# A change to a kernel

A Trainium2 kernel in raw Bass. Each change is traced through the code before it is run; then its result is given, and at the end why.

## The inputs

From the reference program:

~~~python
D_MODEL = 1024
BATCH = 1
SEQ = 2048
DEPTH = 1
CHUNK = 64
N_MIXERS = 3
PLE_DIM = 256
D_FF = 4 * D_MODEL
NORM_EPS = 1e-6
SSM_GROUP = 16
SSM_GROUPS = D_MODEL // SSM_GROUP
SSM_STATE = 64
DT_MIN = 1e-3
DT_MAX = 1e-1
CONV_WIDTH = 3
FOX_HEAD_DIM = 64
FOX_HEADS = D_MODEL // FOX_HEAD_DIM
Q_BLOCK = 128
N_SSM_LAYERS = len(range(0, DEPTH, N_MIXERS))
N_CONV_LAYERS = len(range(1, DEPTH, N_MIXERS))
N_FOX_LAYERS = len(range(2, DEPTH, N_MIXERS))
D_MIX = D_MODEL
EPS = 1e-6
NEG = -1e30
ATT_HEAD_DIM = 64
D_ATT = D_MIX // 4
ATT_HEADS = D_ATT // ATT_HEAD_DIM
ATT_LEFT_CHUNKS = 8
ATT_BAND = (ATT_LEFT_CHUNKS + 1) * CHUNK
MAX_REL = 128
N_REL = 2 * MAX_REL + 1
D_ML = D_MIX // 2
ML_HEADS = 4
ML_HEAD_DIM = D_ML // ML_HEADS
ML_CONV = 4
D_CONV = D_MIX - D_ATT - D_ML
CONV_WIDTH_2 = 31
IN_SIZES = (D_ATT, D_ATT, D_ATT, D_ATT,
            D_ML, D_ML, D_ML, D_ML, D_ML,
            ML_HEADS, ML_HEADS,
            D_CONV, D_CONV, D_CONV)
def setup_inputs(seed=0):
    out = dict(first_inputs(seed))
    for name, value in second_inputs(seed + 1).items():
        if name != "x":
            out[name + "_2"] = value
    return out
def setup_inputs(seed=0):
    import zlib
    import numpy as np
    out = dict(_drawn_inputs(seed))
    spreads = {}
    factors = {'norm_ple': 2.747, 'ssm_lam_re': 8.0, 'ml_b_i_2': 5.173}
    for name, (base, spread) in spreads.items():
        noise = np.random.default_rng([zlib.crc32(name.encode()), seed]).standard_normal(out[name].shape)
        drawn = base * np.exp(spread * noise) if base else spread * noise
        out[name] = __import__('jax').numpy.asarray(drawn.astype(out[name].dtype))
    for name, factor in factors.items():
        out[name] = (out[name] * factor).astype(out[name].dtype)
    return out
~~~

## The kernel

This version passes the check below. Parts that the changes do not touch are left out, as marked.

~~~python
from contextlib import ExitStack
import concourse.bass as bass
from concourse import mybir
ALU = mybir.AluOpType
ACT = mybir.ActivationFunctionType
AX = mybir.AxisListType
F32 = mybir.dt.float32
F32R = mybir.dt.float32r
P = 128
SEQ = 2048
D = 1024
EPS = 1e-6
# ... lines 13 to 27 left out
    def sem(name):
        held.append(nc.alloc_semaphore(name))
        return held[-1]
# ... lines 31 to 33 left out
NP = 32
# ... lines 35 to 38 left out
QS = 2
NS = NP // QS
TB4 = 4
HALF = NP // 2
# ... lines 43 to 49 left out
    sb, ps, sem = tools(nc, ctx)
# ... lines 51 to 119 left out
            def square(i):
                piece, part = i // 4, i % 4
                act.wait_ge(ld_u[piece], 16)
                if i >= 2:
                    act.wait_ge(ss_mm, i - 1)
                gs = piece % 4 * 16 + part * 4
                act.activation(sq[:, i % 2].rearrange("p (g c) -> p g c", c=NCH), U[:, piece // 4, gs:gs + 4],
                               ACT.Square).then_inc(sq_done, 1)
# ... lines 128 to 347 left out
            def square(i):
                pe.wait_ge(sq_done, i + 1)
                for g in range(4):
                    last = pe.matmul(pst[:, i // 16], blk[:], sq[:, i % 2, g * NCH:(g + 1) * NCH],
                                     start=(i % 16 == 0 and g == 0), stop=(i % 16 == 15 and g == 3))
                last.then_inc(ss_mm, 1)
# ... lines 354 to 408 left out
def s5_states(nc, env, d, ctx):
    sb, ps, sem = tools(nc, ctx)
    U, Win, aT, xs = env["U"], env["Win"], env["aT"], env["xs"]
    SC, SU = 8, NCH // 8
    t1 = sb("s5_t1", [P, 2, NP, SU])
# ... lines 414 to 485 left out
            def first(then):
                js = slice(0, BY_DVE)
                then(dve.tensor_copy(ap_ps, ap[:, :, js]), False)
                then(dve.tensor_copy(at_ps, aT[:, :, js]))
                s5_feedout(dve, env, 0, env["ca0"], env["cat"], feed, 0).then_inc(fed, 1)
# ... lines 491 to 499 left out
    sb, ps, sem = tools(nc, ctx)
# ... lines 501 to 600 left out
    sb, ps, sem = tools(nc, ctx)
# ... lines 602 to 635 left out
TB = SEQ // NB
KD = D // P
F_GROUPS, F_TILES = 8, 4
N_GLU, N_MLP, N_PLE, N_FM, N_TM = 2 * KD, F_GROUPS * 2 * F_TILES, KD + 2, 20, 14
TILE_MLP = N_GLU
TILE_PLE = TILE_MLP + N_MLP
TILE_FM = TILE_PLE + N_PLE
TILE_TM = TILE_FM + N_FM
N_TILE = TILE_TM + N_TM
JOB_STAT1 = N_GLU
JOB_MLP = JOB_STAT1 + 1
JOB_STAT2 = JOB_MLP + F_GROUPS * (F_TILES + KD)
# ... lines 648 to 652 left out
TM_COLS = [256, 512, 512, 512]
TM_JOBS = [2, 4, 4, 4]
N_JOB = JOB_TM + sum(TM_JOBS)
N_COPY = N_JOB - JOB_FM
# ... lines 657 to 663 stand in the diff
GI_AT, TM_AT = N_FM, N_FM + 2
KINDS = ["c_b"] * 2 + ["c_a"] * 2 + ["silu"] * 4 + ["conv"] * 8 + ["copy"] * 4 + ["gi"] * 2
KINDS += ["tm"] * (TM_JOBS[0] + TM_JOBS[1]) + ["tm_sigmoid"] * TM_JOBS[2] + ["tm_silu"] * TM_JOBS[3]
BY_ACT = [k in ("c_b", "silu", "tm_sigmoid", "tm_silu") for k in KINDS]
before = lambda j, by_act: sum(b == by_act for b in BY_ACT[:j])
# ... lines 669 to 688 left out
N_XADD = KD + KD * F_GROUPS + KD
assert N_TILE % 2 == 0 and N_JOB % 4 == 0
def dense(nc, env, d, ctx):
    ctx.callback(env["held"].close)
    sb, ps, sem = tools(nc, ctx)
    ident, eps = env["ident"], env["eps"]
    halves = lambda v: v.rearrange("p (a b) -> p a b", a=2)
    X = sb("X", [P, KD, TB])
    x_at = nc.sbuf_base - KD * TB * 4
    Tt = sb("Tt", [P, KD, TB])
# ... lines 699 to 703 left out
    SQ0 = nc.alloc_sbuf_tensor_at("SQ0", [P, 2, TB], F32, offset=nc.sbuf_base - 2 * F_TILES * TB * 4)
    sb("w_pad", [P, WB])
    OPS_H = nc.alloc_sbuf_tensor_at("OPS_H", [P, N_OPS, TB // 2], F32R, offset=t_at)
    OPS_L = nc.alloc_sbuf_tensor_at("OPS_L", [P, N_OPS, TB // 2], F32R, offset=t_at + N_OPS * TB * 2)
    we_at = t_at + 2 * N_OPS * TB * 2
    WE = nc.alloc_sbuf_tensor_at("WE", [P, 3 * WB], F32, offset=we_at)
# ... lines 710 to 712 left out
    WR = [sb(f"WR{i}", [P, TB]) for i in range(2)]
    WH = [sb(f"WH{i}", [P, TB], F32R) for i in range(2)]
    WL = [sb(f"WL{i}", [P, TB], F32R) for i in range(2)]
    VS = sb("VS", [P, 4 * TB])
    TV = [VS[:, TB + i * (TB + TB // 2):TB + (i + 1) * (TB + TB // 2)] for i in range(2)]
    V = [halves(TV[i][:, TB // 2:]) for i in range(2)]
    SG = [halves(VS[:, 0:TB]), VS[:, TB:4 * TB].rearrange("p (a b) -> p a b", a=2)[:, :, 0:TB // 2]]
    RB = sb("RB", [P, TB])
# ... lines 721 to 723 left out
    CV = nc.alloc_sbuf_tensor_at("CV", [P, 2, TB], F32, offset=x_at + cu_n)
    MX = nc.alloc_sbuf_tensor_at("MX", [P, 2, M_TAPS - 1 + TB], F32, offset=x_at + cv_n + cu_n)
    gained_at = lambda k: Tt[:, 4 + k % 2]
    R1 = halves(Tt[:, 0])
# ... lines 728 to 734 stand in the diff
    c_w, c_b = sb("d_cw", [P, 2, C_TAPS]), sb("d_cb", [P, 2])
    gains = sb("gains", [P, 4, KD])
# ... lines 737 to 742 left out
    ps4 = [ps(f"ps_job{i}", [P, 2, TB // 2]) for i in range(4)]
    raw_loaded = [sem("raw_loaded0"), sem("raw_loaded1")]
    hi_done, raw_free = sem("w_hi_done"), sem("w_raw_free")
    job_done, sg_done, mix_done, xadd = sem("job_done"), sem("sg_done"), sem("mix_done"), sem("x_added")
    sq_done, acc_done, ln_done, r_done = sem("sq_done"), sem("acc_done"), sem("ln_done"), sem("r_done")
    t_done, ah_done, al_done, xfin = sem("t_done"), sem("ah_done"), sem("al_done"), sem("x_final")
# ... lines 749 to 761 stand in the diff
    rsT = sb("rsT", [P, TB // P])
    half = lambda n: slice(n * (TB // 2), (n + 1) * (TB // 2))
# ... lines 764 to 768 left out
    with nc.Block() as block:
        @block.sync
        def _(sp):
# ... lines 772 to 775 left out
            def load(w, tile, s, n):
                free, at = (w + 1, tile) if n == 0 else (sp.snap(w + 1), sp.snap(tile, min_val=0, max_val=N_TILE - 1))
                sp.wait_ge(raw_free, free)
                tile = bass.ds(at, 1)
                sp.dma_start(WR[s][:], d["wall"][tile].rearrange("o p n -> p (o n)")).then_inc(raw_loaded[s], 16)
            for s in range(2):
                load(s, s, s, 0)
            for tb in range(NB):
# ... lines 784 to 786 left out
                sp.dma_start(X[:], d["x_feat"][:, :, tok:tok + TB].rearrange("k p n -> p k n")).then_inc(ld_x, 16)
# ... lines 788 to 806 left out
        def _(act):
# ... lines 808 to 820 left out
            for tb in range(NB):
# ... lines 822 to 855 left out
                def last_norms():
# ... lines 857 to 860 left out
                    act.activation(V[1][:], V[1][:], ACT.Exp, scale=-0.5).then_inc(r_done, 1)
# ... lines 862 to 873 left out
                inverse_rms(JOB_STAT1, 1, halves(RB[:]))
                def group(fg, last):
                    w1 = w0 + fg * F_TILES + TILE_MLP // 2
                    g = fg + F_GROUPS * tb
                    jobs = job0 + fg * (F_TILES + KD)
                    def hi_op(i, name, src):
                        act.copy(OPS_H[:, op_at(name, i)], src).then_inc(fh_done, 1)
                    def hi_main(q):
                        act.wait_ge(ws_done, 16 * g + 4 * (q + 1))
                        whi(w1 + (F_TILES + q) // 2, q % 2)
                    def hi_sums(q):
# ... lines 885 to 945 stand in the diff
                    squared(3)
                with act.Fori(0, F_GROUPS - 1) as fg:
                    group(fg, False)
                group(F_GROUPS - 1, True)
# ... lines 950 to 952 left out
                for k in range(2):
                    act.copy(FH[:, k], Tt[:, k]).then_inc(ph_done, 1)
                act.preload_act_table_set("natural_log_exp_and_others")
                inverse_rms(JOB_STAT2, 2, halves(RB[:]))
# ... lines 957 to 970 left out
                def store_rows(i):
                    ks = X_PARTS[i]
# ... lines 973 to 983 left out
                def take(j):
                    src, fn = ps4[slot_of(j)][:], ACT.Sigmoid if KINDS[j] in ("c_b", "tm_sigmoid") else ACT.Silu
# ... lines 986 to 989 left out
                    elif BY_ACT[j]:
# ... lines 991 to 994 left out
                        for i, t in enumerate(tiles_of(g, n)):
                            step = act.activation(V[j % 2][:, i], src[:, i], fn, scale=rsT[:, t:t + 1])
# ... lines 997 to 1051 left out
        def _(pool):
            pool.memset(ones[:], 1.0 / D).then_inc(ones_set, 1)
            pool.sem_inc(raw_free, 2)
            pool.sem_inc(fl_done, 2)
            pool.sem_inc(wel_done, 1)
            pool.wait_ge(gh_done, 1)
            pool.tensor_tensor(gwl[:], gwr[:], gwh[:].bitcast(F32), ALU.subtract).then_inc(gl_done, 1)
            def lo(w, s, dst, src, raw):
                pool.wait_ge(hi_done, w + 1)
                pool.tensor_tensor(dst, raw, src.bitcast(F32), ALU.subtract).then_inc(raw_free, 1)
            def wlo(w, s):
                lo(w, s, WL[s][:], WH[s][:], WR[s][:])
            for s in range(2):
                wlo(s, s)
            for tb in range(NB):
                w0 = tb * N_TILE
                def lo_part(k):
                    pool.wait_ge(ah_done, 24 * tb + (16 + k + 1))
                    pool.wait_ge(t_done, 8 * tb + (k + 1))
                    pool.tensor_tensor(AL[:, k], gained_at(k), AH[:, k].bitcast(F32), ALU.subtract).then_inc(al_done, 1)
                with pool.Fori(0, N_GLU // 2) as b:
                    for s in range(2):
                        wlo(w0 + 2 * b + (s + 2), s)
                def group(fg):
# ... lines 1076 to 1085 stand in the diff
                    rows = lambda v: v.rearrange("p (a b) -> p a b", b=TB // 2)
# ... lines 1087 to 1125 stand in the diff
                    lo(w0 + (TILE_PLE + 2 + i), i, FL[:, 2 + i], FH[:, 2 + i], WR[i][:])
                for k in range(2):
                    pool.wait_ge(ph_done, 2 * tb + k + 1)
                    pool.tensor_tensor(FL[:, k], Tt[:, k], FH[:, k].bitcast(F32), ALU.subtract).then_inc(pl_done, 1)
                with pool.Fori(0, KD // 2) as b:
                    for s in range(2):
                        wlo(w0 + 2 * b + (TILE_PLE + 4 + s), s)
# ... lines 1133 to 1137 left out
                for i in range(N_TM):
                    g = 0 if i < 2 else (i + 2) // 4
                    c = (i if i < 2 else (i - 2) % 4) * P
                    lo(w0 + (TILE_TM + i), i % 2, GL[g % 2][:, :, c:c + P], GH[g % 2][:, :, c:c + P],
                       WR[i % 2][:].rearrange("p (k n) -> p k n", k=KD))
                if tb + 1 < NB:
                    for s in range(2):
                        wlo(w0 + (N_TILE + s), s)
                    for n in range(2):
                        for k in range(KD):
                            pool.wait_ge(yh_done, 16 * tb + 8 * n + k + 1)
                            pool.tensor_tensor(AL[:, k, half(n)], YR[:, k, half(n)], AH[:, k, half(n)].bitcast(F32),
                                               ALU.subtract).then_inc(yl_done, 1)
        @block.vector
        def _(dve):
# ... lines 1153 to 1158 stand in the diff
            dve.memset(mx_tail[:], 0.0).then_inc(mc, 1)
            dve.sem_inc(conv_out, 1)
            dve.wait_ge(tails_set, 1)
# ... lines 1162 to 1165 left out
            for tb in range(NB):
                job0 = tb * N_JOB
                def mix(job, base, m, s):
                    dve.wait_ge(sg_done, 16 * tb + base + m + 3)
                    dve.wait_ge(job_done, job0 + 2 * m + (job + 2))
                    dve.wait_ge(xadd, N_XADD * tb + m + (1 + (KD * F_GROUPS + KD if base else 0)))
                    if base == 0:
                        dve.wait_ge(st_out[s], 16 * N_STORE * tb + 16)
                    dve.tensor_tensor(V[s][:], ps4[(job + 2 * s + 1) % 4][:], SG[s][:], ALU.mult).then_inc(mix_done, 1)
                    dve.wait_ge(mix_done, 16 * tb + base + m + 3)
                    xm = X[:, bass.ds(m, 1), :].rearrange("p o (a n) -> p (o a) n", a=2)
                    dve.tensor_tensor(xm, xm, V[s][:], ALU.add).then_inc(xadd, 1)
                def scale_gate(m):
# ... lines 1179 to 1181 left out
                    dve.tensor_tensor(SG[m % 2][:], ps4[(JOB_PLE + 2 * m) % 4][:], halves(RB[:]), ALU.mult).then_inc(gsc_done, 1)
                def add_up(n, acc):
                    dve.wait_ge(sq_done, 32 * tb + (n + 1))
                    first = n % 8 == 0 if n < 16 else n < 18
# ... lines 1186 to 1202 left out
                def last_norms():
# ... lines 1204 to 1208 left out
                    dve.tensor_tensor(V[0][:], ps4[slot_of(3)][:], V[0][:], ALU.mult).then_inc(ms_done, 1)
                    dve.wait_ge(r_done, 4 * tb + 4)
                    dve.wait_ge(ms_done, tb + 1)
                    dve.tensor_tensor(halves(RB[:]), V[1][:], R1, ALU.mult).then_inc(rr_done, 1)
# ... lines 1213 to 1221 left out
                for k in range(KD - 2):
                    add_up(k, halves(RB[:]))
# ... lines 1224 to 1227 left out
                for k in range(KD - 2, KD):
                    add_up(k, halves(RB[:]))
                for k in range(KD - 2, KD):
                    lo_part(0, k)
# ... lines 1232 to 1316 stand in the diff
                        if last:
                            add_up(8 + 2 * q + i, halves(RB[:]))
                    def lows(k):
# ... lines 1320 to 1382 stand in the diff
                for m in range(KD):
                    if m == KD - 1:
                        for k in range(2):
# ... lines 1386 to 1397 left out
                def convolve(j, i):
# ... lines 1399 to 1402 left out
                    dve.tensor_tensor(halves(x[:, M_TAPS - 1:]), ps4[slot_of(j)][:], halves(RB[:]), ALU.mult).then_inc(copied, 1)
# ... lines 1404 to 1406 left out
                    for k in range(M_TAPS):
                        xk = halves(x[:, k:k + TB])
                        dve.wait_ge(mc, m0 + (k + 1))
                        if k == 0:
                            step = dve.tensor_scalar(out[:], xk, m_w[:, i, 0:1], m_b[:, i:i + 1], ALU.mult, ALU.add)
                        else:
                            step = dve.scalar_tensor_tensor(out[:], xk, m_w[:, i, k:k + 1], out[:], ALU.mult, ALU.add)
                        step.then_inc(conv_out if k == M_TAPS - 1 else mc, 1)
                    dve.tensor_copy(mx_tail[:, i], x[:, tail]).then_inc(mc, 1)
                def add_tap(n):
                    k, t = n // 2, n % 2
                    xk = CU[:, t, k:k + TB]
                    if k == 0:
                        dve.wait_ge(cu_done, CU_INC * tb + 3 * t + 3)
                        step = dve.tensor_scalar(CV[:, t], xk, c_w[:, t, 0:1], c_b[:, t:t + 1], ALU.mult, ALU.add)
                    else:
                        dve.wait_ge(tap, N_TAP * tb + (n - 1))
                        step = dve.scalar_tensor_tensor(CV[:, t], xk, c_w[:, t, k:k + 1], CV[:, t], ALU.mult, ALU.add)
                    step.then_inc(tap, 1)
                taps = 0
                for j in range(N_COPY):
                    if not BY_ACT[j]:
                        dve.wait_ge(job_done, job0 + (JOB_FM + j + 1))
                    src = ps4[slot_of(j)]
# ... lines 1431 to 1477 left out
        def _(pe):
# ... lines 1479 to 1533 left out
            for tb in range(NB):
# ... lines 1535 to 1555 left out
                def group(fg, first):
                    w1 = w0 + fg * (2 * F_TILES) + TILE_MLP
                    x1 = N_XADD * tb + KD * fg
                    g = fg + F_GROUPS * tb
                    def product_of(p, q, ks=(0, 1)):
                        w, b = RIGHT[p]
                        s, at = (q % 2, W_MAIN[w]) if w in W_MAIN else (None, W_SUM[w])
                        wh, wl = (WEH, WEL) if s is None else (WH[s], WL[s])
                        for i in ks:
                            cols, op = slice((2 * at + i) * P, (2 * at + i + 1) * P), op_at(b, i)
                            for n, (l, r) in enumerate(((wh, OPS_H), (wh, OPS_L), (wl, OPS_H))):
# ... lines 1567 to 1612 stand in the diff
                    if first:
                        pe.wait_ge(mix_done, 16 * tb + (KD - 1 + 2))
                        pe.wait_ge(sg_done, 16 * tb + (KD + 2))
                        two_by_passes([((JOB_MLP + f) % 4, *tile(f % 2), lambda f=f: pe.wait_ge(raw_free, w1 + (3 + f)))
# ... lines 1617 to 1620 left out
                    for f in range(2 if first else 0, F_TILES):
                        pe.wait_ge(raw_free, w1 + (f + 3))
                        pe.wait_ge(xadd, x1 + ((6 if f == 0 else KD) + 2))
                        if f == 0:
                            pe.wait_ge(p_read[5], 4 * g)
# ... lines 1626 to 1654 stand in the diff
                    group(fg, False)
                gate01 = [((JOB_PLE + 2 * m) % 4, *tile(m)) for m in range(2)]
                def gate_part(m, ks):
                    slot, wh, wl = gate01[m]
                    for n, t in enumerate(halves_of):
                        for k in ks:
                            if m == 0 and n == 0:
                                pe.wait_ge(al_done, 24 * tb + (8 + k + 1))
                            for i, (l, r) in enumerate(((wh(k), AH[:, k, t]), (wh(k), AL[:, k, t]), (wl(k), AH[:, k, t]))):
                                last = pe.matmul(ps4[slot][:, n], l, r, start=(k == 0 and i == 0), stop=(k == KD - 1 and i == 2))
                    return last
                for m in range(2):
                    pe.wait_ge(raw_free, w0 + (TILE_PLE + 3 + m))
                    pe.wait_ge(xadd, N_XADD * tb + (KD + KD * F_GROUPS + 2 * m))
# ... lines 1669 to 1687 left out
                def slot_read(j):
# ... lines 1689 to 1692 left out
                    elif j >= 4:
                        by_act = BY_ACT[j - 4]
                        done = before(j - 4, by_act) + 1
# ... lines 1696 to 1735 left out
A_HEADS, A_DIM = 4, 64
A_TILES = A_HEADS * A_DIM // P
QB = 128
N_QB = SEQ // QB
WIN = 512 + QB
# ... lines 1741 to 1757 left out
def attention(nc, env, d, ctx):
    sb, ps, sem = tools(nc, ctx)
# ... lines 1760 to 1762 left out
    env["wl"] = wl = env["weights"].enter_context(nc.sbuf_tensor("o_wl", [P, KD, D], F32R, side="right"))
# ... lines 1764 to 1790 left out
    s_done, b_done, n_done, e_done, t_done, p_done, pv_done, rc_done, zr_done, m_done, may_add = (
        sem(f"at_{n}") for n in ("s_done", "b_done", "n_done", "e_done", "t_done", "p_done", "pv_done", "rc_done", "zr_done",
                                 "m_done", "may_add"))
# ... lines 1794 to 1905 left out
            def copy(u, g):
                act.wait_ge(t_done, 2 * u + g + 1)
                if u >= 2:
                    act.wait_ge(pv_done, u - 1)
                nb = n_keys(u)
                act.copy(pT[:, u % 2, g, 0:nb], t_ps[:, 0:nb * QB].rearrange("p (t n) -> p t n", n=QB)).then_inc(p_done, 1)
# ... lines 1912 to 2080 left out
MC = 128
N_MC = SEQ // MC
M_SCALE = float(P) ** -0.5
M_W = M_HEADS * P
CW = P + 1
LG = 2
N_MIXED = KD
N_AM = KD - C_TILES
OT = P
# ... lines 2090 to 2092 left out
        sb, ps, sem = tools(nc, ctx)
# ... lines 2094 to 2099 left out
        self.ld, self.a_done, self.v_done, self.st, self.turned, self.tok_done = (
            sem(f"m_{n}") for n in ("ld_gates", "a_done", "v_done", "st_rows", "turned", "tok_done"))
# ... lines 2102 to 2117 left out
        a_done, v_done = self.a_done, self.v_done
# ... lines 2119 to 2128 left out
        n, v_done = [0], self.v_done
# ... lines 2130 to 2184 left out
def mlstm_chunks(nc, env, d, ctx):
# ... lines 2186 to 2190 left out
    sb, ps, sem = tools(nc, ctx)
    ident, eps, rows = env["ident"], env["eps"], env["rows"]
    H, R = M_HEADS, rows.n
# ... lines 2194 to 2197 left out
    ks = sb("m_ks", [P, 2, H, LG * MC])
# ... lines 2199 to 2228 left out
    S = {n: sem(f"m_{n}_done") for n in names}
# ... lines 2230 to 2459 left out
    sb, ps, sem = tools(nc, ctx)
# ... lines 2461 to 2572 left out
    glu, w1, w2 = a["ssm_w_glu"][0], a["mlp_w1"][0], a["mlp_w2"][0]
# ... lines 2574 to 2578 left out
    for fg in range(F_GROUPS):
# ... lines 2580 to 2647 left out
~~~

## The check

Each version is built for the chip and then run in the instruction-level simulator with its race detector on. The run must end, and the outputs must be finite and agree with the reference within bounds. A version can fail by a data race, a semaphore race, a deadlock, NaN or inf, wrong values, a read of memory that it has not written, or a refusal by the build. The simulator fills memory that was never written with NaN and refuses most reads of bytes that still belong to an earlier tile.

## Change 1, to the kernel above

~~~diff
--- before.py
+++ after.py
@@ -657,7 +657,7 @@
 N_OPS, WB = 14, 2 * P
 OP1 = {"T1": 0, "B11": 1}
 OP2 = {"T2": 0, "T4": 1, "T3": 2, "B21": 3, "B22": 4}
-F_OPS, F_SQ, F_T = 9, 5, 8
+F_HI, F_LO, F_B, F_SQ, F_T = 9, 6, 3, 5, 8
 RIGHT = {1: ("W11", "B11"), 2: ("W12", "B21"), 3: ("S4", "B22"), 4: ("W22", "T4"), 5: ("S1", "T1"), 6: ("S2", "T2"), 7: ("S3", "T3")}
 W_MAIN, W_SUM = {"W11": 0, "W12": 1, "S3": 2, "W22": 3}, {"S1": 0, "S2": 1, "S4": 2}
 C_B, C_A, C_Z, A_Z, M_QK, A_QK = (slice(*v) for v in ((0, 2), (2, 4), (4, 6), (6, 8), (8, 16), (16, 20)))
@@ -728,7 +728,7 @@
     X_PARTS = (slice(0, 3), slice(3, KD))
     assert cu_n <= 3 * TB * 4
     RB1, RB2 = Tt[:, KD - 2], Tt[:, KD - 1]
-    square_at = lambda n: halves(SQ0[:, n % 2]) if n < 8 else (SG[0], V[1])[n % 2] if n < 16 else halves(Tt[:, 2 + n % 2])
+    square_at = lambda n: halves(SQ0[:, n % 2]) if n < 8 else (SG[0], V[1])[n % 2][:] if n < 16 else halves(Tt[:, 2 + n % 2])
     ple = lambda F, m: (lambda k: F[:, 2 + m // 4, (2 * (m % 4) + k) * P:(2 * (m % 4) + k + 1) * P])
     cu_tail, mx_tail = sb("cu_tail", [P, 2, C_TAPS - 1]), sb("mx_tail", [P, 8, M_TAPS - 1])
     m_w, m_b = sb("d_mw", [P, 8, M_TAPS]), sb("d_mb", [P, 8])
@@ -749,13 +749,14 @@
     relu_done, v_done, fh_done, fl_done = sem("relu_done"), sem("v_done"), sem("fh_done"), sem("fl_done")
     tt_done, ws_done, weh_done, wel_done = sem("tt_done"), sem("ws_done"), sem("weh_done"), sem("wel_done")
     p_done = {p: sem(f"p{p}_done") for p in (1, 2, 3, 5, 6, 7)}
-    p_read = {p: sem(f"p{p}_read") for p in (1, 2, 3, 5, 6, 7)}
-    x1_done, xu_done, u3_done, own_done = (sem(n) for n in ("x1_done", "xu_done", "u3_done", "own_done"))
-    C1, U2, U3 = (TV[0][:, i * (TB // 2):(i + 1) * (TB // 2)] for i in range(3))
+    p_read = {p: sem(f"p{p}_read") for p in (2, 3, 5, 6, 7)}
+    bl_done, p1_added, u2_added = sem("bl_done"), sem("p1_added"), sem("u2_added")
+    c1_done, u_done, uc_done = sem("c1_done"), sem("u_done"), sem("uc_done")
+    C1, U2 = (TV[0][:, i * (TB // 2):(i + 1) * (TB // 2)] for i in range(2))
     def op_at(name, i):
         return 2 * i + OP1[name] if name in OP1 else 4 + 5 * i + OP2[name]
     def bank(p, q):
-        slot, n = {1: (1 + q % 2, 0), 5: (1, 1), 6: (3, 0), 3: (3, 1), 2: (2, 1), 7: (0, 0), 4: (0, 1)}[p]
+        slot, n = {1: (1 + q % 2, 0), 5: (1, 1), 6: (3, 0), 3: (3, 1), 2: (2, 1), 7: (0, 1), 4: (0, 0)}[p]
         return ps4[slot][:, n]
     ld_x, ld_y, ld_p, ld_g = sem("ld_x"), sem("ld_y"), sem("ld_p"), sem("ld_gains")
     yh_done, yl_done, scaled, rs_done = sem("yh_done"), sem("yl_done"), sem("scaled"), sem("rs_done")
@@ -885,61 +886,75 @@
                         act.wait_ge(ws_done, 16 * g + 4 * (q + 1))
                         act.wait_ge(p_done[3], 4 * g + q + 1)
                         act.copy(WEH[:], WE[:]).then_inc(weh_done, 1)
-                    def first_product(q):
+                    def square(f, n, v, dst):
+                        act.wait_ge(relu_done, F_SQ * g + n)
+                        act.activation(dst, v, ACT.Square).then_inc(v_done, 1)
+                    def keep_p1(q):
                         act.wait_ge(p_done[1], 4 * g + q + 1)
                         if q == 0:
-                            act.wait_ge(fl_done, F_OPS * g + (2 + 4))
-                        elif q == 1:
-                            act.wait_ge(own_done, g + 1)
+                            act.wait_ge(fl_done, F_LO * g + 5)
                         else:
-                            act.wait_ge(p_read[6], 4 * g + q)
-                            act.wait_ge(x1_done, 3 * g + q - 1)
-                        act.copy(C1, bank(1, q)).then_inc(p_read[1], 1)
+                            act.wait_ge(u_done, 4 * g + q)
+                        act.copy(C1, bank(1, q)).then_inc(c1_done, 1)
+                    def keep_u2(q):
+                        act.wait_ge(u2_added, 4 * g + q + 1)
+                        act.copy(U2, bank(6, q)).then_inc(uc_done, 1)
                     def squared(q):
                         for k in (2 * q, 2 * q + 1) if last else ():
                             squares(8 + k, k, KD * F_GROUPS + k + 1)
                             hi_part(1, k)
+                    act.wait_ge(p_read[6], 4 * g + 1)
+                    act.wait_ge(fl_done, F_LO * g + 2)
                     for f in range(2):
                         act.wait_ge(job_done, jobs + (JOB_MLP + f + 1))
                         whi(w1 + 1, f)
+                        square(f, f + 1, ps4[(JOB_MLP + f) % 4][:], V[f])
                         act.wait_ge(tt_done, F_T * g + f + 1)
                         act.copy(OPS_H[:, 2 * f:2 * f + 2].rearrange("p a b -> p (a b)"), TV[f][:, 0:TB]).then_inc(fh_done, 1)
                     act.wait_ge(job_done, jobs + (JOB_MLP + 3))
                     hi_main(0)
                     hi_sums(0)
+                    second, third = (ps4[(JOB_MLP + f) % 4] for f in (2, 3))
+                    square(2, 3, second[:], second[:])
                     act.wait_ge(v_done, F_SQ * g + 3)
-                    act.copy(OPS_H[:, 7:9], SG[0][:]).then_inc(fh_done, 1)
+                    act.copy(OPS_H[:, 7:9], second[:]).then_inc(fh_done, 1)
                     act.wait_ge(tt_done, F_T * g + 5)
                     act.copy(OPS_H[:, 4:7].rearrange("p a b -> p (a b)"), TV[0]).then_inc(fh_done, 1)
                     act.wait_ge(job_done, jobs + (JOB_MLP + 4))
                     hi_main(1)
+                    square(3, 4, third[:, 1], third[:, 1])
+                    act.wait_ge(v_done, F_SQ * g + 4)
+                    hi_op(1, "B22", third[:, 1])
+                    square(3, 5, third[:, 0], third[:, 0])
+                    act.wait_ge(v_done, F_SQ * g + 5)
+                    hi_op(1, "B21", third[:, 0])
                     act.wait_ge(tt_done, F_T * g + 6)
                     hi_op(1, "T2", TV[1][:, 0:TB // 2])
-                    act.wait_ge(v_done, F_SQ * g + 4)
-                    hi_op(1, "B22", SG[0][:, 1])
-                    first_product(0)
                     act.wait_ge(tt_done, F_T * g + 7)
                     hi_op(1, "T3", V[1][:, 1])
-                    act.wait_ge(v_done, F_SQ * g + 5)
-                    hi_op(1, "B21", SG[0][:, 0])
                     act.wait_ge(tt_done, F_T * g + 8)
                     hi_op(1, "T4", V[1][:, 0])
-                    first_product(1)
+                    keep_p1(0)
+                    keep_u2(0)
+                    keep_p1(1)
                     hi_sums(1)
                     act.wait_ge(job_done, jobs + (JOB_MLP + F_TILES + 2))
                     hi_main(2)
+                    keep_u2(1)
+                    hi_sums(2)
                     if last:
-                        act.wait_ge(fl_done, 2 + F_OPS * F_GROUPS * (tb + 1))
+                        act.wait_ge(fl_done, 2 + F_LO * F_GROUPS * (tb + 1))
                     squared(0)
-                    hi_sums(2)
                     act.wait_ge(job_done, jobs + (JOB_MLP + F_TILES + 4))
                     hi_main(3)
-                    first_product(2)
+                    keep_p1(2)
+                    keep_u2(2)
+                    hi_sums(3)
                     squared(1)
-                    hi_sums(3)
                     act.wait_ge(job_done, jobs + (JOB_MLP + F_TILES + 6))
                     whi(w1 + F_TILES, 0)
-                    first_product(3)
+                    keep_p1(3)
+                    keep_u2(3)
                     squared(2)
                     act.wait_ge(job_done, jobs + (JOB_MLP + F_TILES + 8))
                     whi(w1 + F_TILES, 1)
@@ -1076,10 +1091,19 @@
                     w1 = w0 + fg * (2 * F_TILES) + TILE_MLP
                     g = fg + F_GROUPS * tb
                     def lo_ops(n, at, src):
-                        pool.wait_ge(fh_done, F_OPS * g + n)
+                        pool.wait_ge(fh_done, F_HI * g + n)
                         pool.tensor_tensor(OPS_L[:, at], src, OPS_H[:, at].bitcast(F32), ALU.subtract).then_inc(fl_done, 1)
-                    def lo_op(n, name, src):
-                        lo_ops(n, op_at(name, 1), src)
+                    def weight_sums(q):
+                        w, n = WR[q % 2], 16 * g + 4 * q
+                        part = lambda i: slice(i * WB, (i + 1) * WB)
+                        pool.wait_ge(raw_loaded[q % 2], 16 * (tb * (N_TILE // 2) + fg * F_TILES + (TILE_MLP + F_TILES + q) // 2) + 16)
+                        pool.wait_ge(wel_done, 4 * g + q + 1)
+                        pool.tensor_tensor(WE[:, part(0)], w[:, part(2)], w[:, part(3)], ALU.add).then_inc(ws_done, 1)
+                        pool.wait_ge(ws_done, n + 1)
+                        pool.tensor_tensor(WE[:, part(1)], WE[:, part(0)], w[:, part(0)], ALU.subtract).then_inc(ws_done, 1)
+                        pool.tensor_tensor(w[:, part(2)], w[:, part(0)], w[:, part(2)], ALU.subtract).then_inc(ws_done, 1)
+                        pool.wait_ge(ws_done, n + 2)
+                        pool.tensor_tensor(WE[:, part(2)], w[:, part(1)], WE[:, part(1)], ALU.subtract).then_inc(ws_done, 1)
                     def lo_sums(q):
                         pool.wait_ge(weh_done, 4 * g + q + 1)
                         pool.tensor_tensor(WEL[:], WE[:], WEH[:].bitcast(F32), ALU.subtract).then_inc(wel_done, 1)
@@ -1087,39 +1111,24 @@
                     for f in range(2):
                         wlo(w1 + (f + 2), f)
                         lo_ops(f + 1, slice(2 * f, 2 * f + 2), rows(TV[f][:, 0:TB]))
+                    weight_sums(0)
                     wlo(w1 + F_TILES, 0)
                     lo_sums(0)
-                    lo_ops(3, slice(7, 9), SG[0][:])
+                    weight_sums(1)
                     lo_ops(4, slice(4, 7), rows(TV[0]))
                     wlo(w1 + (F_TILES + 1), 1)
-                    lo_op(5, "T2", TV[1][:, 0:TB // 2])
-                    lo_op(6, "B22", SG[0][:, 1])
-                    lo_op(7, "T3", V[1][:, 1])
-                    lo_op(8, "B21", SG[0][:, 0])
-                    lo_op(9, "T4", V[1][:, 0])
-                    def add_c1(q):
-                        pool.wait_ge(p_read[1], 4 * g + q + 1)
-                        pool.wait_ge(xadd, N_XADD * tb + KD * fg + (KD + 2))
-                        xm = X[:, 2 * q, half(0)]
-                        pool.tensor_tensor(xm, xm, C1, ALU.add).then_inc(x1_done, 1)
-                    def add_u2(q):
-                        pool.wait_ge(p_read[6], 4 * g + q + 1)
-                        pool.wait_ge(p_read[5], 4 * g + q + 1)
-                        xm = X[:, 2 * q, half(1)]
-                        pool.tensor_tensor(xm, xm, U2, ALU.add).then_inc(xu_done, 1)
+                    lo_ops(7, op_at("T2", 1), TV[1][:, 0:TB // 2])
+                    lo_ops(8, op_at("T3", 1), V[1][:, 1])
+                    lo_ops(9, op_at("T4", 1), V[1][:, 0])
                     lo_sums(1)
-                    add_c1(1)
+                    weight_sums(2)
                     wlo(w1 + (F_TILES + 2), 0)
-                    add_u2(1)
                     lo_sums(2)
-                    add_c1(2)
+                    weight_sums(3)
                     wlo(w1 + (F_TILES + 3), 1)
-                    add_u2(2)
                     lo_sums(3)
-                    wlo(w1 + 2 * F_TILES, 0)
-                    add_c1(3)
-                    add_u2(3)
-                    wlo(w1 + (2 * F_TILES + 1), 1)
+                    for f in range(2):
+                        wlo(w1 + (2 * F_TILES + f), f)
                 with pool.Fori(0, F_GROUPS) as fg:
                     group(fg)
                 for i in range(2):
@@ -1153,6 +1162,7 @@
             dve.memset(V[0][:, 0, 0:1], 0.0).then_inc(mix_done, 2)
             dve.memset(V[0][:, 0, 1:2], 0.0).then_inc(xadd, 2)
             dve.sem_inc(gsc_done, 2)
+            dve.sem_inc(p_read[6], 1)
             dve.memset(V[0][:, 0, 3:4], 0.0).then_inc(copied, 4)
             dve.wait_ge(copied, 4)
             dve.memset(cu_tail[:], 0.0).then_inc(tails_set, 1)
@@ -1232,85 +1242,65 @@
                 def group(fg, last):
                     g = fg + F_GROUPS * tb
                     jobs = job0 + fg * (F_TILES + KD)
-                    w1 = tb * (N_TILE // 2) + fg * F_TILES + TILE_MLP // 2
-                    n1, n2 = (slice(i, i + 1) for i in range(2))
-                    def relu_square(f, dst, ns, n):
+                    n1, n2 = 0, 1
+                    def relu(f, ns, n):
+                        v = ps4[(JOB_MLP + f) % 4][:, ns]
                         dve.wait_ge(job_done, jobs + (JOB_MLP + f + 1))
-                        dve.scalar_tensor_tensor(dst[:, ns], ps4[(JOB_MLP + f) % 4][:, ns], 0.0, halves(RB[:])[:, ns],
-                                                 ALU.max, ALU.mult).then_inc(relu_done, 1)
-                        dve.wait_ge(relu_done, F_SQ * g + n)
-                        dve.tensor_tensor(dst[:, ns], dst[:, ns], dst[:, ns], ALU.mult).then_inc(v_done, 1)
-                        dve.wait_ge(v_done, F_SQ * g + n)
+                        dve.scalar_tensor_tensor(v, v, 0.0, halves(RB[:])[:, ns], ALU.max, ALU.mult).then_inc(relu_done, 1)
                     def second_t2(i):
-                        dve.wait_ge(fl_done, F_OPS * g + (2 + i + 1))
+                        dve.wait_ge(fl_done, F_LO * g + (2 + i + 1))
+                        dve.wait_ge(fh_done, F_HI * g + (5 if i else 3))
                         t1 = TV[i][:, 0:TB // 2]
-                        dve.tensor_tensor(t1, SG[0][:, 1], t1, ALU.subtract).then_inc(tt_done, 1)
+                        dve.tensor_tensor(t1, ps4[(JOB_MLP + 2 + i) % 4][:, 1], t1, ALU.subtract).then_inc(tt_done, 1)
                     def second_t3(i):
-                        dve.tensor_tensor(V[i][:, 1], SG[0][:, 1], V[i][:, 1], ALU.subtract).then_inc(tt_done, 1)
+                        dve.tensor_tensor(V[i][:, 1], ps4[(JOB_MLP + 2 + i) % 4][:, 1], V[i][:, 1], ALU.subtract).then_inc(tt_done, 1)
                     def second_t4(i):
                         dve.wait_ge(tt_done, F_T * g + 3 + 3 * i)
-                        dve.tensor_tensor(V[i][:, 0], SG[0][:, 0], TV[i][:, 0:TB // 2], ALU.subtract).then_inc(tt_done, 1)
-                    def weight_sums(q):
-                        w, n = WR[q % 2], 16 * g + 4 * q
-                        part = lambda i: slice(i * WB, (i + 1) * WB)
-                        dve.wait_ge(raw_loaded[q % 2], 16 * (w1 + (F_TILES + q) // 2) + 16)
-                        dve.wait_ge(wel_done, 4 * g + q + 1)
-                        dve.tensor_tensor(WE[:, part(0)], w[:, part(2)], w[:, part(3)], ALU.add).then_inc(ws_done, 1)
-                        dve.wait_ge(ws_done, n + 1)
-                        dve.tensor_tensor(WE[:, part(1)], WE[:, part(0)], w[:, part(0)], ALU.subtract).then_inc(ws_done, 1)
-                        dve.tensor_tensor(w[:, part(2)], w[:, part(0)], w[:, part(2)], ALU.subtract).then_inc(ws_done, 1)
-                        dve.wait_ge(ws_done, n + 2)
-                        dve.tensor_tensor(WE[:, part(2)], w[:, part(1)], WE[:, part(1)], ALU.subtract).then_inc(ws_done, 1)
+                        dve.wait_ge(fh_done, F_HI * g + (6 if i else 3))
+                        dve.tensor_tensor(V[i][:, 0], ps4[(JOB_MLP + 2 + i) % 4][:, 0], TV[i][:, 0:TB // 2], ALU.subtract).then_inc(tt_done, 1)
+                    def low_rows(n, at, src):
+                        dve.wait_ge(fh_done, F_HI * g + n)
+                        dve.tensor_tensor(OPS_L[:, at], src, OPS_H[:, at].bitcast(F32), ALU.subtract).then_inc(bl_done, 1)
                     def x_half(q, m, n):
                         return X[:, 2 * q + m, half(n)]
-                    def done(p, q):
-                        dve.wait_ge(p_done[p], 4 * g + q + (2 if p == 3 else 1))
+                    def twice(v):
+                        return v[:, None, :].to_broadcast([P, 2, TB // 2])
+                    def first(q):
+                        dve.wait_ge(c1_done, 4 * g + q + 1)
+                        xm = x_half(q, 0, 0)
+                        dve.tensor_tensor(xm, xm, bank(1, q), ALU.add).then_inc(p1_added, 1)
                     def fifth(q):
-                        done(5, q)
-                        for m in range(2):
-                            xm = x_half(q, m, 1)
-                            step = dve.tensor_tensor(xm, xm, bank(5, q), ALU.add)
-                        step.then_inc(p_read[5], 1)
+                        dve.wait_ge(p_done[5], 4 * g + q + 1)
+                        xm = X[:, 2 * q:2 * q + 2, half(1)]
+                        dve.tensor_tensor(xm, xm, twice(bank(5, q)), ALU.add).then_inc(p_read[5], 1)
                     def sixth(q):
-                        done(6, q)
-                        dve.wait_ge(p_read[1], 4 * g + q + 1)
-                        if q > 1:
-                            dve.wait_ge(xu_done, 3 * g + q - 1)
-                        dve.tensor_tensor(U2, C1, bank(6, q), ALU.add).then_inc(p_read[6], 1)
-                    def seventh(q):
-                        done(7, q)
-                        dve.wait_ge(p_read[6], 4 * g + q + 1)
-                        dve.tensor_tensor(U3, U2, bank(7, q), ALU.add).then_inc(p_read[7], 1)
-                        dve.wait_ge(p_read[7], 4 * g + q + 1)
+                        dve.wait_ge(p_done[6], 4 * g + q + 1)
+                        dve.wait_ge(c1_done, 4 * g + q + 1)
+                        dve.tensor_tensor(bank(6, q), C1, bank(6, q), ALU.add).then_inc(u_done, 1)
+                        dve.wait_ge(u_done, 4 * g + q + 1)
                         dve.wait_ge(p_read[5], 4 * g + q + 1)
-                        xm = x_half(q, 1, 1)
-                        dve.tensor_tensor(xm, xm, U3, ALU.add)
-                        xm = x_half(q, 1, 0)
-                        dve.tensor_tensor(xm, xm, U3, ALU.add).then_inc(u3_done, 1)
-                    def own_adds():
-                        dve.wait_ge(p_read[5], 4 * g + 1)
-                        dve.wait_ge(p_read[6], 4 * g + 1)
-                        for v, n in ((C1, 0), (U2, 1)):
-                            xm = x_half(0, 0, n)
-                            step = dve.tensor_tensor(xm, xm, v, ALU.add)
-                        step.then_inc(own_done, 1)
+                        xm = x_half(q, 0, 1)
+                        dve.tensor_tensor(xm, xm, bank(6, q), ALU.add).then_inc(u2_added, 1)
                     def third(q):
-                        done(3, q)
-                        if q:
-                            dve.wait_ge(xu_done, 3 * g + q)
-                        else:
-                            dve.wait_ge(own_done, g + 1)
+                        dve.wait_ge(p_done[3], 4 * g + q + 2)
+                        dve.wait_ge(u2_added, 4 * g + q + 1)
                         xm = x_half(q, 0, 1)
                         dve.tensor_tensor(xm, xm, bank(3, q), ALU.add).then_inc(p_read[3], 1)
+                    def seventh(q):
+                        dve.wait_ge(p_done[7], 4 * g + q + 1)
+                        dve.wait_ge(uc_done, 4 * g + q + 1)
+                        dve.tensor_tensor(bank(7, q), U2, bank(7, q), ALU.add).then_inc(p_read[6], 1)
+                        dve.wait_ge(p_read[6], 4 * g + q + 2)
+                        xm = halves(X[:, 2 * q + 1])
+                        dve.tensor_tensor(xm, xm, twice(bank(7, q)), ALU.add).then_inc(p_read[7], 1)
                     def second(q):
-                        done(2, q)
-                        if q:
-                            dve.wait_ge(x1_done, 3 * g + q)
+                        dve.wait_ge(p_done[2], 4 * g + q + 1)
+                        dve.wait_ge(p1_added, 4 * g + q + 1)
                         xm = x_half(q, 0, 0)
                         dve.tensor_tensor(xm, xm, bank(2, q), ALU.add).then_inc(p_read[2], 1)
                     def fourth(q):
                         dve.wait_ge(job_done, jobs + (JOB_MLP + F_TILES + 2 * q + 2))
-                        dve.wait_ge(u3_done, 4 * g + q + 1)
+                        dve.wait_ge(p_read[7], 4 * g + q + 1)
                         xm = x_half(q, 1, 0)
                         dve.tensor_tensor(xm, xm, bank(4, q), ALU.add).then_inc(xadd, 2)
                     def sums(q, i):
@@ -1320,63 +1310,55 @@
                         if last:
                             lo_part(1, k)
                     dve.wait_ge(r_done, 4 * tb + 1)
-                    dve.wait_ge(fl_done, F_OPS * g + 2)
                     for f in range(2):
-                        relu_square(f, V[f], slice(0, 2), f + 1)
+                        relu(f, slice(0, 2), f + 1)
+                        dve.wait_ge(v_done, F_SQ * g + f + 1)
                         dve.tensor_tensor(TV[f][:, 0:TB // 2], V[f][:, 1], V[f][:, 0], ALU.subtract).then_inc(tt_done, 1)
-                    weight_sums(0)
-                    relu_square(2, SG[0], slice(0, 2), 3)
+                    relu(2, slice(0, 2), 3)
                     second_t2(0)
                     second_t3(0)
                     second_t4(0)
-                    weight_sums(1)
-                    dve.wait_ge(fl_done, F_OPS * g + (2 + 3))
-                    relu_square(3, SG[0], n2, 4)
+                    low_rows(3, slice(7, 9), ps4[(JOB_MLP + 2) % 4][:])
+                    relu(3, 1, 4)
+                    relu(3, 0, 5)
                     second_t2(1)
                     second_t3(1)
-                    relu_square(3, SG[0], n1, 5)
+                    second_t4(1)
+                    low_rows(5, op_at("B22", 1), ps4[(JOB_MLP + 3) % 4][:, 1])
                     fifth(0)
-                    second_t4(1)
+                    low_rows(6, op_at("B21", 1), ps4[(JOB_MLP + 3) % 4][:, 0])
                     if last:
                         dve.wait_ge(al_done, 24 * tb + 8)
+                    first(0)
                     sixth(0)
-                    own_adds()
+                    third(0)
                     seventh(0)
-                    third(0)
                     second(0)
                     fourth(0)
+                    first(1)
+                    second(1)
                     fifth(1)
-                    weight_sums(2)
                     sixth(1)
-                    sums(0, 0)
+                    third(1)
                     seventh(1)
-                    third(1)
-                    second(1)
-                    sums(0, 1)
                     fourth(1)
-                    fifth(2)
-                    weight_sums(3)
-                    sixth(2)
-                    sums(1, 0)
-                    seventh(2)
-                    third(2)
-                    second(2)
-                    sums(1, 1)
-                    fourth(2)
-                    fifth(3)
-                    sixth(3)
-                    sums(2, 0)
-                    seventh(3)
-                    third(3)
-                    second(3)
-                    sums(2, 1)
-                    fourth(3)
-                    for k in range(KD - 2):
+                    for q in (2, 3):
+                        first(q)
+                        fifth(q)
+                        sixth(q)
+                        sums(q - 2, 0)
+                        third(q)
+                        seventh(q)
+                        sums(q - 2, 1)
+                        second(q)
+                        fourth(q)
+                    for k in range(4):
                         lows(k)
-                    sums(3, 0)
-                    sums(3, 1)
-                    lows(KD - 2)
-                    lows(KD - 1)
+                    for q in (2, 3):
+                        sums(q, 0)
+                        sums(q, 1)
+                        lows(2 * q)
+                        lows(2 * q + 1)
                 with dve.Fori(0, F_GROUPS - 1) as fg:
                     group(fg, False)
                 group(F_GROUPS - 1, True)
@@ -1567,46 +1549,27 @@
                                 last = pe.matmul(bank(p, q), l[:, cols], r[:, op], start=(i == 0 and n == 0), stop=(i == 1 and n == 2))
                         if 1 in ks:
                             last.then_inc(job_done, 2) if p == 4 else last.then_inc(p_done[p], 1)
-                    def operands(n):
-                        if n:
-                            pe.wait_ge(fl_done, F_OPS * g + (2 + n))
+                    def low_parts(n):
+                        pe.wait_ge(fl_done, F_LO * g + (2 + n))
+                    def low_parts_b(n):
+                        pe.wait_ge(bl_done, F_B * g + n)
+                    def read(p, q):
+                        if q:
+                            pe.wait_ge(p_read[p], 4 * g + q + (1 if p == 6 else 0))
                     def product1(q):
                         pe.wait_ge(raw_free, w1 + (F_TILES + q + 3))
-                        if q == 0:
-                            pe.wait_ge(relu_done, F_SQ * g + 3)
-                            operands(2)
-                        elif q > 1:
-                            pe.wait_ge(p_read[1], 4 * g + q - 1)
+                        if q > 1:
+                            pe.wait_ge(p1_added, 4 * g + q - 1)
+                            pe.wait_ge(c1_done, 4 * g + q - 1)
                         product_of(1, q)
                     def product5(q):
                         pe.wait_ge(wel_done, 4 * g + q + 2)
-                        if q:
-                            pe.wait_ge(p_read[5], 4 * g + q)
+                        read(5, q)
                         product_of(5, q)
-                    def product2(q, ks=(0, 1), n=0):
-                        operands(n)
-                        if q:
-                            pe.wait_ge(p_read[2], 4 * g + q)
-                        product_of(2, q, ks)
-                    def product6(q, ks=(0, 1), n=0):
-                        operands(n)
-                        if q:
-                            pe.wait_ge(p_read[6], 4 * g + q)
-                        product_of(6, q, ks)
-                    def product3(q, n=0):
-                        operands(n)
-                        if q:
-                            pe.wait_ge(p_read[3], 4 * g + q)
-                        product_of(3, q)
-                    def product7(q, n=0):
-                        operands(n)
-                        if q:
-                            pe.wait_ge(p_read[7], 4 * g + q)
-                        else:
-                            pe.wait_ge(relu_done, F_SQ * g + 5)
-                        product_of(7, q)
-                    def product4(q, n=0):
-                        operands(n)
+                    def pair_product(p, q, ks=(0, 1)):
+                        read(p, q)
+                        product_of(p, q, ks)
+                    def product4(q):
                         if q:
                             pe.wait_ge(xadd, x1 + (KD + 2 + 2 * q))
                         product_of(4, q)
@@ -1626,29 +1589,37 @@
                         if (JOB_MLP + f) % 4 == JOB_STAT1 % 4:
                             pe.wait_ge(r_done, 4 * tb + 1)
                         job((JOB_MLP + f) % 4, KD, *tile(f % 2), AH, AL)
+                    low_parts(2)
                     product1(0)
                     product5(0)
-                    product2(0, (0,), 3)
-                    product6(0, (0,), 4)
+                    low_parts_b(1)
+                    pair_product(2, 0, (0,))
+                    low_parts(3)
+                    pair_product(6, 0, (0,))
                     product1(1)
-                    product6(0, (1,), 5)
-                    product3(0, 6)
-                    product7(0, 7)
-                    product2(0, (1,), 8)
-                    product4(0, 9)
-                    product2(1)
+                    low_parts(4)
+                    pair_product(6, 0, (1,))
+                    low_parts_b(2)
+                    pair_product(3, 0)
+                    low_parts(5)
+                    pair_product(7, 0)
+                    low_parts_b(3)
+                    pair_product(2, 0, (1,))
+                    low_parts(6)
+                    product4(0)
+                    pair_product(2, 1)
                     product5(1)
-                    product6(1)
-                    product3(1)
-                    product7(1)
+                    pair_product(6, 1)
+                    pair_product(3, 1)
+                    pair_product(7, 1)
                     product4(1)
                     for q in (2, 3):
                         product1(q)
                         product5(q)
-                        product6(q)
-                        product3(q)
-                        product7(q)
-                        product2(q)
+                        pair_product(6, q)
+                        pair_product(3, q)
+                        pair_product(7, q)
+                        pair_product(2, q)
                         product4(q)
                 group(0, True)
                 with pe.Fori(1, F_GROUPS) as fg:
~~~

### Trace

1. Hunks in order.
- Constants: `F_OPS` becomes `F_HI`=9 (fh_done), `F_LO`=6 (fl_done), `F_B`=3 (bl_done).
- `square_at` gains `[:]`.
- Semaphores: p_read[1], x1_done, xu_done, u3_done, own_done go; bl_done, p1_added, u2_added, c1_done, u_done, uc_done come. U3 goes. `bank` 7 becomes ps4[0][:,1], `bank` 4 becomes ps4[0][:,0].
- ScalarE: `square`, `keep_p1`, `keep_u2`; squares of f=2,3 stay in place in PSUM.
- - GpSimd: takes `weight_sums`, loses the `SG[0]`-sourced lows and the X adds.
- VectorE: p_read[6] starts at 1; relu in place in PSUM; `low_rows`; all X adds read PSUM banks.
- TensorE: waits rewritten as `low_parts`, `low_parts_b`, `read`.

2. Slots and banks. JOB_STAT1=16, JOB_MLP=17, so f=0..3 use slots 1,2,3,0. `second`=ps4[3], `third`=ps4[0]. Do the two halves of one slot share a bank? `gate_part` sends one matmul output to `ps4[slot][:, n]`, so TB//2 is at most 512. The old code had `product2(1)` writing ps4[2][:,1] with only p_read[2], while `first_product(1)` read ps4[2][:,0]. `SQ0` and the weight parts give more: WR is [P,TB] and is cut into four parts of WB=256, so TB=1024. Each half is 512 fp32, a full 2 KiB bank. Eight halves are eight banks. The Trainium skill, PSUM page, states that two engines on one bank and quadrant at once collide, reads against reads included, so read pairs are traced too.

3. Counts per group. fh_done: f0, f1 (2), 7:9 (3), 4:7 (4), B22 (5), B21 (6), T2, T3, T4 (7,8,9): 9. fl_done: two f, 4:7, T2, T3, T4: 6, start value 2. bl_done: 3. relu_done and v_done: 5 each. tt_done: 2+3+3=8. p_read[6]: 4 per group over a start of 1. All agree with the constants.

4. Start of a group, ScalarE writes V[0], V[1]. V[0] is TV[0][512:], which holds U2 (TV[0][512:1024]). `act.wait_ge(p_read[6], 4 * g + 1)` means seventh(3) of group g-1 has read U2; for g=0 the start value meets it. C1 readers: sixth(3) precedes on VectorE, and keep_u2(3) waited on u2_added after u_done. `fl_done >= 6g+2` covers GpSimd reads of V and TV. Is SG[1], a view of VS[1024:4096], still read by mix at g=0? `square` waits relu_done, which VectorE increments after its earlier mix code; job f0 for `first` waits mix_done. In the last group, `squares` use V[1] after `fl_done >= 2+6*8*(tb+1)`. Closed.

5. Jobs f=0,1 in slots 1,2. relu after job_done, square after relu_done, the T1 subtract after v_done. product1(0) overwrites ps4[1][:,0]; the relu_done wait is gone, but `low_parts(2)` needs fl_done 6g+4, which follows fh_done 2, which follows tt_done, which follows v_done 2. Slots 1 and 2 are thus free for products 1, 5, 2.

6. Slot 3 (f=2). ScalarE squares in place, waits v_done 3, copies to OPS_H 7:9 (fh 3). second_t2(0) waits fh 3, so VectorE reads come after. Product 6 overwrites ps4[3][:,0] after `low_parts_b(1)`; low_rows(3) is the last VectorE reader, and its bl_done fires on its completion. second_t3/t4(0) are covered by `low_parts(3)`, via fh 4 via tt 5. Product 3 on ps4[3][:,1] comes later still.

7. Slot 0 (f=3). Half 1: square, hi B22 (fh 5), then second_t2(1) waits fh 5. Half 0: relu 5, square, hi B21 (fh 6), second_t4(1) waits fh 6. Product 7 writes half 1 after bl 2 and fl 5 (tt 7): readers t2, t3, low B22 done. Product 4 writes half 0 after bl 3 and fl 6 (tt 8). second_t3(1) writes V[1][:,1] after fl 6g+4 passed in second_t2(1). Closed.

8. OPS_L 7:9 and B entries written by VectorE in group g against TensorE reads in g-1: relu waits job_done of group g, and matmuls complete in program order by the TensorE page of the Trainium skill. Ordered.

9. C1 and U2. keep_p1(0) waits fl 6g+5, after GpSimd read TV[0]; keep_u2(0) follows. keep_p1(q) waits u_done 4g+q. keep_u2(q) overwrites U2, last read by seventh(q-1). It waits u2_added 4g+q+1, from the second op of sixth(q). seventh(q-1) itself waited `p_read[6] >= 4g+q+1` on VectorE before sixth(q) issues, so the read is complete. Bank 6: VectorE finishes (u2_added), ScalarE reads (uc_done), seventh increments p_read[6], TensorE `read(6,q)` waits 4g+q+1. Serial.

10. Bank of product 1. `first` waits c1_done, so ScalarE's read ends first. product1(q>1) waits p1_added and c1_done 4g+q-1. product1(1) writes ps4[2][:,0], free by step 5. Next group: job f0 writes slot 1 after xadd x1+8, that is fourth(2) of g-1, and p_read[5] 4g. bank(1,2)=ps4[1][:,0] was read by first(2), complete since second(2) waited p1_added before fourth(2). Job f1 waits xadd x1+10, fourth(3), which covers first(3), p_read[7], and second(3) ahead of it. third(3) precedes seventh(3). No gap new here.

11. X updates on VectorE. x_half(q,0,0): first, then second waits p1_added. x_half(q,0,1): fifth, sixth waits p_read[5], third waits u2_added. X[2q+1]: seventh follows sixth's p_read[5] wait; fourth waits p_read[7]. Across groups: first(0) after relu of group g, which follows job waits on xadd. `squared` reads X[2q] after xadd of fourth(q); does fourth cover second(q), issued just before without a wait? The old code had the same order, and for ScalarE the increment of a later FIFO instruction is the signal; for q=1 second is earlier yet. Not a changed relation.

12. GpSimd `weight_sums`. Same-partition operands, all SBUF. The third op writes w part2 after op 1's read (ws n+1). wlo follows via hi_done, after hi_main's ws wait. Op 4 reads w part1 only. weight_sums(q+1) waits wel_done 4g+q+2, set by lo_sums(q). WEH/WEL overwrite: hi_sums waits p_done[3], after products 5, 6.

13. Deadlock? hi_sums(1) needs ws 8: weight_sums(1) needs raw_loaded for tile 5 in WR[1], freed by wlo(w1+3), earlier on GpSimd. second_t2(0) needs fl 6g+3, before weight_sums(0). keep_u2(0) needs sixth(0): product 6 needs fl 4, from fh 7, already issued. keep_p1(1) needs u_done. product7(1) needs p_read[7], seventh(0) needs product 7(0). keep_u2(1) follows hi_main(2), needing job product4(0) and weight_sums(2), after lo_sums(1). hi_sums(2) needs product3(1), which needs p_read[6] 4g+2 from seventh(0). In the last group sums(0,·) in q=2 needs squared(0), which precedes keep_p1(2); squared(1) follows keep_u2(2); the second pair of squares needs its slots freed by sums(0,·), done before seventh(2). squared(2) after keep_u2(3) and squared(3) depend on add_up and lo_part pacing whose lines are left out.

14. Legality. Each VectorE op has one PSUM input; relu's in-place PSUM write is fp32. In-place PSUM writes leave written-bits alone, and each group opens with start. Values: U2 = C1+P6 added to (0,1), U3 to both halves of row 2q+1, as before. Net semaphores grow by one.

15. Counts, banks and buffer reuse all close on printed waits. The riskiest new access is the ScalarE overwrite of U2 in keep_u2, closed by seventh's own `dve.wait_ge(p_read[6], 4 * g + q + 2)` ahead of sixth. The last-group reordering rests partly on unprinted lines. The forecast is a pass.

Verdict before the run: it passes the check (chance of passing: 66 in 100).

### Result

The version passed the check. It also gave the right result on a Trainium2 chip.

## Why change 1 passed

A near version failed with a data race:

~~~text
PsumBankConflict: PSUM bank conflict (core 0): Activation READ(ps_job3) and the earlier DVE READ(ps_job3) both use PSUM bank 7, partitions 0-31, and nothing orders them: the earlier instruction is DVE instruction #411 and engine Activation is only synchronized with DVE instructions through #409.
Prior Instruction I-5315 : DVE TensorTensor out=[dt.float32@VS_set+2048:[[4096, 128], [1, 512]]] in=[dt.float32@ps_job3_set+512:[[1024, 128], [1, 512]], dt.float32@VS_set+2048:[[4096, 128], [1, 512]]] op=AluOpType.subtract  update:S[tt_done]++1
[cut]
~~~

From that version to this one (the hunks that bear on the fault; 6 others are left out):

~~~diff
--- before.py
+++ after.py
@@ -1250,5 +1250,5 @@
                     def second_t2(i):
                         dve.wait_ge(fl_done, F_LO * g + (2 + i + 1))
-                        dve.wait_ge(v_done, F_SQ * g + 3 + i)
+                        dve.wait_ge(fh_done, F_HI * g + (5 if i else 3))
                         t1 = TV[i][:, 0:TB // 2]
                         dve.tensor_tensor(t1, ps4[(JOB_MLP + 2 + i) % 4][:, 1], t1, ALU.subtract).then_inc(tt_done, 1)
~~~

The deciding rule is in the Trainium skill, PSUM page, and the message applies it: two engines may not use one bank and quadrant at once, read against read included. The change leaves the f=2 squares in PSUM, so both ScalarE and VectorE read `ps4[3]`.

The message's VectorE instruction writes 512 elements at VS+2048. `TV[0]` starts at 1024 and `V[0]` at 1536, so this is `V[0][:, 1]`, the output of `second_t3(0)`, which reads `ps4[3][:, 1]`, bank 7. The ScalarE reader is not named. It is likely `act.copy(OPS_H[:, 7:9], second[:])`, which reads both halves.

In the near version `second_t2` waited on `v_done` at `F_SQ * g + 3 + i`. For i=0 the copy waits on that same value, so the square released both engines together. ScalarE had last synchronized at #409, likely `relu(2, ...)`.

Both instructions also stand in the passing version. There `second_t2` has `dve.wait_ge(fh_done, F_HI * g + (5 if i else 3))`. The copy is the third `fh_done` increment of the group, so the wait passes only after it completes. `second_t3(0)` has no wait of its own and is queued behind that one.

The passing version gave the right result on a chip. The near version on a chip: not run.

The trace in hindsight. One clause of step 13 is false: it puts `sums(0,·)` before `seventh(2)`, but in the q loop only `sums(0, 0)` precedes `seventh(q)`, and `sums(0, 1)` follows it. No deadlock comes of it, since `keep_u2(2)`, which `seventh(2)` waits for, stands ahead of `squared(1)` on ScalarE. Step 6 decided it: "second_t2(0) waits fh 3, so VectorE reads come after", resting on the bank size and the read-against-read rule of step 2. The message's strides confirm TB=1024. Step 15 ranked the U2 overwrite as riskiest, while the near version's run points to the shared reads of `ps4[3]`. Steps 4, 12 and 13 rested partly on left-out lines (`squares`, `whi`, `add_up`, `lo_part`). Step 11 leaned on "The old code had the same order" and on VectorE queue order. The pass settles step 13's deadlock doubt for the checked run.

To carry over. When a change leaves a result in PSUM for both ScalarE and VectorE to read, list the readers per bank and quadrant and check that what the second engine waits on implies the first reader's completion, not only the producer's, which releases both at once.
